# A change to a kernel

A Trainium2 kernel in Tile. Each change is traced through the code before it is run; then its result is given, and at the end why.

## The inputs

From the reference program:

~~~python
D_MODEL = 1024
BATCH = 1
SEQ = 1024
DEPTH = 2
N_CONV_LAYERS = DEPTH // 2
N_MLA_LAYERS = DEPTH - N_CONV_LAYERS
CONV_WIDTH = 3
V_HEAD_DIM = 128
N_HEADS = D_MODEL // V_HEAD_DIM
QK_NOPE_DIM = 128
QK_ROPE_DIM = 64
KV_LORA_RANK = D_MODEL // 4
Q_LORA_RANK = 3 * D_MODEL // 8
D_FF = -(-8 * D_MODEL // (3 * 256)) * 256
ROPE_THETA = 10000.0
RMS_EPS = 1e-6
Q_BLOCK = 128
kernel_name = "yoco_shortconv_mla_hybrid"
_drawn_inputs = setup_inputs
def setup_inputs(seed: int = 0) -> dict:
    key = jax.random.key(seed)
    ks = iter(jax.random.split(key, 32))
    f32 = jnp.float32
    res_scale = (2 * DEPTH) ** -0.5
    def w(shape, fan_in, extra=1.0):
        return jax.random.normal(next(ks), shape, f32) * (fan_in ** -0.5) * extra
    def gain(shape):
        return 1.0 + 0.02 * jax.random.normal(next(ks), shape, f32)
    na, nm = N_CONV_LAYERS, N_MLA_LAYERS
    x = jax.random.normal(next(ks), (BATCH, SEQ, D_MODEL), f32)
    positions = jnp.broadcast_to(jnp.arange(SEQ, dtype=jnp.int32), (BATCH, SEQ))
    return {
        "x": x,
        "positions": positions,
        "conv_norm_g": gain((na, D_MODEL)),
        "conv_w_in": w((na, D_MODEL, 3 * D_MODEL), D_MODEL),
        "conv_w": w((na, CONV_WIDTH, D_MODEL), CONV_WIDTH),
        "conv_w_out": w((na, D_MODEL, D_MODEL), D_MODEL, res_scale),
        "conv_ffn_norm_g": gain((na, D_MODEL)),
        "conv_ffn_w13": w((na, D_MODEL, 2 * D_FF), D_MODEL),
        "conv_ffn_w2": w((na, D_FF, D_MODEL), D_FF, res_scale),
        "kv_norm_g": gain((D_MODEL,)),
        "w_dkv": w((D_MODEL, KV_LORA_RANK + QK_ROPE_DIM), D_MODEL),
        "kv_latent_norm_g": gain((KV_LORA_RANK,)),
        "w_ukv": w((KV_LORA_RANK, N_HEADS * (QK_NOPE_DIM + V_HEAD_DIM)), KV_LORA_RANK),
        "mla_norm_g": gain((nm, D_MODEL)),
        "mla_w_dq": w((nm, D_MODEL, Q_LORA_RANK), D_MODEL),
        "mla_q_norm_g": gain((nm, Q_LORA_RANK)),
        "mla_w_uq": w((nm, Q_LORA_RANK, N_HEADS * (QK_NOPE_DIM + QK_ROPE_DIM)), Q_LORA_RANK),
        "mla_w_o": w((nm, N_HEADS * V_HEAD_DIM, D_MODEL), N_HEADS * V_HEAD_DIM, res_scale),
        "mla_ffn_norm_g": gain((nm, D_MODEL)),
        "mla_ffn_w13": w((nm, D_MODEL, 2 * D_FF), D_MODEL),
        "mla_ffn_w2": w((nm, D_FF, D_MODEL), D_FF, res_scale),
        "final_norm_g": gain((D_MODEL,)),
    }
def setup_inputs(seed=0):
    import zlib
    import numpy as np
    out = dict(_drawn_inputs(seed))
    spreads = {}
    factors = {'conv_norm_g': 3.21,
     'conv_ffn_norm_g': 6.997,
     'kv_norm_g': 8.0,
     'kv_latent_norm_g': 8.0,
     'mla_norm_g': 8.0,
     'mla_q_norm_g': 8.0,
     'mla_ffn_norm_g': 23.564,
     'final_norm_g': 8.724}
    for name, (base, spread) in spreads.items():
        noise = np.random.default_rng([zlib.crc32(name.encode()), seed]).standard_normal(out[name].shape)
        drawn = base * np.exp(spread * noise) if base else spread * noise
        out[name] = __import__('jax').numpy.asarray(drawn.astype(out[name].dtype))
    for name, factor in factors.items():
        out[name] = (out[name] * factor).astype(out[name].dtype)
    return out
~~~

## The kernel

This version passes the check below. Parts that the changes do not touch are left out, as marked.

~~~python
from contextlib import ExitStack
import numpy as np
import concourse.bass as bass
import concourse.tile as tile
from concourse import mybir
from concourse._compat import with_exitstack
F32 = mybir.dt.float32
F32R = mybir.dt.float32r
I32 = mybir.dt.int32
AF = mybir.ActivationFunctionType
ALU = mybir.AluOpType
AX = mybir.AxisListType
P = 128
S = 1024
D = 1024
KD = D // P
DFF = 2816
KF = DFF // P
H = 8
ROPE = 64
KVL = 256
QL = 384
EPS = 1e-6
SCALE = float((128 + ROPE) ** -0.5)
FMAX = float(np.finfo(np.float32).max)
GROUP = 3
SQ0 = 3
ATT_PS = (2, 4)
DEPTH = 2
NPT = 9
TC = {"schedule_with_timeline_sim": True}
def _parts(value, nparts, bits):
    out, rest = [], value
    for _ in range(nparts):
        e = np.floor(np.log2(abs(rest)))
        q = 2.0 ** (e - bits + 1)
        a = np.floor(rest / q) * q
        out.append(float(a))
        rest -= a
    return out
@with_exitstack
def trunk(ctx, tc, aps, out):
    nc = tc.nc
    A = aps
    const = ctx.enter_context(tc.tile_pool(name="const", bufs=1))
    slots = ctx.enter_context(tc.tile_pool(name="slots", bufs=1))
    phase = {}
    def enter(name):
        if "stack" in phase:
            phase["stack"].close()
        phase["stack"] = ExitStack()
        phase["pool"] = phase["stack"].enter_context(tc.tile_pool(name=name, bufs=1))
    def enter_psum(two, one):
        if "pstack" in phase:
            phase["pstack"].close()
        phase["pstack"] = ExitStack()
        phase["psum"] = phase["pstack"].enter_context(tc.tile_pool(name="ps", bufs=1, space=bass.MemoryType.PSUM))
        phase["ps"] = (two, one)
    small = ctx.enter_context(tc.tile_pool(name="small", bufs=2))
    dram = ctx.enter_context(tc.tile_pool(name="dram", bufs=1, space=bass.MemoryType.DRAM))
    NSLOT = 30
    def slot(name, dt=F32, shape=None):
        return slots.tile(shape or [P, S], dt, name=name, tag="act", bufs=NSLOT)
    tmp = lambda name, shape=None, dt=F32: slot(name, dt, shape)
    def raw_tile(name):
        return slots.tile([P, S], F32, name=name, tag="raw", bufs=5)
    def hi_tile(name):
        return slots.tile([P, S], F32R, name=name, tag="whi", bufs=4)
    def lo_tile(name):
        return slots.tile([P, S], F32R, name=name, tag="wlo", bufs=4)
    def pslot(name, tag, bufs, dt=F32, shape=None):
        return phase["pool"].tile(shape or [P, S], dt, name=name, tag=tag, bufs=bufs)
    def work(name, shape=None, dt=F32):
        return pslot(name, "t", 7, dt, shape or [P, S])
    def half_tile(name):
        return pslot(name, "u", 2, F32, [P, 512])
    def ps2(name):
        return phase["psum"].tile([P, S], F32, name=name, tag="ps2", bufs=phase["ps"][0])
    def ps1(name):
        return phase["psum"].tile([P, 512], F32, name=name, tag="ps1", bufs=phase["ps"][1])
    def move(dst, src):
        nc.gpsimd.dma_start(dst, src)
    def split(hi, lo, src, gain=None, eng=None):
        if gain is None:
            nc.scalar.copy(out=hi, in_=src)
            (eng or nc.vector).tensor_tensor(lo, src, hi.bitcast(F32), ALU.subtract)
        else:
            nc.scalar.activation(hi, src, AF.Copy, scale=gain)
            nc.vector.scalar_tensor_tensor(lo, src, gain, hi.bitcast(F32), ALU.mult, ALU.subtract)
    def weight(name, src, shape, parts=None):
        raw, hi, lo = raw_tile(name + "_raw"), lo_tile(name + "_hi"), lo_tile(name + "_lo")
        n = int(np.prod(shape[1:]))
        view = lambda t: t[:, :n].rearrange("p (k m) -> p k m", m=shape[2])
        if parts is not None:
            dst = raw[:, :n].rearrange("p (k h m) -> p k h m", k=parts[0], h=parts[1])
            for k in range(parts[0]):
                nc.sync.dma_start(dst[:, k], src[:, k])
        else:
            nc.sync.dma_start(view(raw), src)
        return raw, hi, lo, n, view
    def wsplit(name, src, shape, parts=None):
        raw, hi, lo, n, view = weight(name, src, shape, parts)
        split(hi[:, :n], lo[:, :n], raw[:, :n], eng=nc.gpsimd)
        return view(hi), view(lo)
    def halves_of(ps):
        return [ps[:, :512], ps[:, 512:]] if not isinstance(ps, list) else ps
    def gemm(ps, wh, wl, xh, xl, kc, first=True, last=True):
        ps = halves_of(ps)
        hs = [slice(0, 512), slice(512, S)]
        for i, k in enumerate(kc):
            st, en = first and i == 0, last and i == len(kc) - 1
            for q in range(2):
                nc.tensor.matmul(ps[q], lhsT=wh(k), rhs=xh(k)[:, hs[q]], start=st, stop=False)
            for q in range(2):
                nc.tensor.matmul(ps[q], lhsT=wh(k), rhs=xl(k)[:, hs[q]], start=False, stop=False)
            for q in range(2):
                nc.tensor.matmul(ps[q], lhsT=wl(k), rhs=xh(k)[:, hs[q]], start=False, stop=en)
    def three(ps, wh, wl, xh, xl, st, en):
        nc.tensor.matmul(ps, lhsT=wh, rhs=xh, start=st, stop=False)
        nc.tensor.matmul(ps, lhsT=wh, rhs=xl, start=False, stop=False)
        nc.tensor.matmul(ps, lhsT=wl, rhs=xh, start=False, stop=en)
    ident = const.tile([P, P], F32, name="ident")
    ones = const.tile([P, P], F32, name="ones")
    nc.vector.memset(ones, 1.0)
    vec = const.tile([P, P], F32, name="vec")
# ... lines 126 to 142 left out
    cmask = const.tile([P, P], F32, name="cmask")
    nc.gpsimd.dma_start(cmask, A["cmask"])
    def gcol(nm, k):
        return vec[:, col[nm] + k:col[nm] + k + 1]
    def square_acc(acc, src, first, new=tmp):
        if first:
            nc.scalar.activation(acc, src, AF.Square)
        else:
            sq = new("sq")
            nc.scalar.activation(sq, src, AF.Square)
            nc.vector.tensor_tensor(acc, acc, sq, ALU.add)
    def rsqrt(sums, nt, dim):
        var = small.tile([P, KD], F32, name="var")[:, :nt]
        nc.vector.tensor_scalar(var, sums, 1.0 / dim, EPS, ALU.mult, ALU.add)
        r = small.tile([P, KD], F32, name="r")[:, :nt]
        nc.scalar.activation(r, var, AF.Sqrt)
        nc.vector.reciprocal(r, r)
        e = small.tile([P, KD], F32, name="e")[:, :nt]
        nc.vector.tensor_tensor(e, r, r, ALU.mult)
        nc.vector.tensor_tensor(e, e, var, ALU.mult)
        nc.vector.tensor_scalar(e, e, -0.5, 1.5, ALU.mult, ALU.add)
        rs = small.tile([P, KD], F32, name="rs", bufs=3)[:, :nt]
        nc.vector.tensor_tensor(rs, r, e, ALU.mult)
        return rs
    def token_sums(blocks):
        sp = ps1("sp")
        for tb, parts in enumerate(blocks):
            for i, a in enumerate(parts):
                nc.tensor.matmul(sp[:, tb:tb + 1], lhsT=a, rhs=ones[:, 0:1], start=i == 0, stop=i == len(parts) - 1)
        return sp[:, :len(blocks)]
    def blocks_of(*tiles, n=4):
        return [[t[:, b * P:(b + 1) * P] for t in tiles] for b in range(n)]
    def diagonals(dg, rs, nt):
        nc.vector.tensor_tensor(dg[:, :nt * P].rearrange("p (a b) -> p a b", b=P),
                                ident.unsqueeze(1).broadcast_to([P, nt, P]),
                                rs.unsqueeze(2).broadcast_to([P, nt, P]), ALU.mult)
    def bcast(dg, n):
        out = []
        for q in range(n):
            rp = ps1("rp")
            nc.tensor.matmul(rp, lhsT=ones, rhs=dg[:, q * 512:(q + 1) * 512], start=True, stop=True)
            out.append(rp)
        return out
    def diag(new, sums, nt, dim=D):
        dg = new("dg")[:, :nt * P]
        diagonals(dg, rsqrt(sums, nt, dim), nt)
        return dg
    class Stream:
        def __init__(self):
            self.h = [None] * KD
            self.acc = None
    st = Stream()
    hd = dram.tile([KD, P, S], F32, name="hd")
    md = {"conv": dram.tile([KD, P, S], F32, name="md_conv")}
    for nm in ("f1", "f2"):
        md[nm] = dram.tile([7, KF // 2, P, 512], F32, name="md_" + nm)
        md[nm + "w"] = dram.tile([7, (KF // 2 + 1) // 2, P, S], F32, name="mw_" + nm)
    class Steps:
        def __init__(self):
            self.pe, self.pre, self.post = [], {}, {}
        def add(self, fn):
            self.pe.append(fn)
            return len(self.pe) - 1
        def before(self, n, *fns):
            self.pre.setdefault(max(n, 0), []).extend(fns)
        def after(self, n, *fns):
            self.post.setdefault(n, []).extend(fns)
        def run(self):
            end = max([len(self.pe)] + [n + 1 for n in (*self.pre, *self.post)])
            with tc.manual_schedule():
                for n in range(end):
                    for fn in self.pre.get(n, ()):
                        fn()
                    if n < len(self.pe):
                        self.pe[n]()
                    for fn in self.post.get(n, ()):
                        fn()
    class Operand:
        def __init__(self, gname):
            self.gname, self.raw, self.X, self.late = gname, {}, {}, []
        def block(self, f, t, kk, R):
            b = slot("xraw")
            for c in range(2):
                k = f * 4 + 2 * kk + c
                nc.vector.scalar_tensor_tensor(b[:, c * 512:(c + 1) * 512], st.h[k][:, t * 512:(t + 1) * 512],
                                               gcol(self.gname, k), R, ALU.mult, ALU.mult)
            self.raw.setdefault((f, t), {})[kk] = b
            return b
        def flush(self):
            while self.late:
                self.late.pop(0)()
        def part(self, name, kk, b):
            hi, lo = slot("xh", F32R), slot("xl", F32R)
            nc.scalar.copy(out=hi, in_=b)
            self.late.append(lambda: nc.vector.tensor_tensor(lo, b, hi.bitcast(F32), ALU.subtract))
            self.X.setdefault(name, {})[kk] = (hi, lo)
        def first(self, f, kk, R):
            b = self.block(f, 0, kk, R)
            self.flush()
            self.part((f, 0), kk, b)
        def sub(self, o, a, b):
            nc.vector.tensor_tensor(o, a, b, ALU.subtract)
        def second(self, new):
            B, T2 = self.raw, {}
            def t12(kk):
                self.flush()
                self.sub(B[0, 0][kk], B[0, 1][kk], B[0, 0][kk])
                T2[kk] = slot("xraw")
                self.sub(T2[kk], B[1, 1][kk], B[0, 0][kk])
                self.part("T2", kk, T2[kk])
            def t3(kk):
                self.sub(B[0, 1][kk], B[1, 1][kk], B[0, 1][kk])
                self.flush()
                self.part("T3", kk, B[0, 1][kk])
            def t1(kk):
                self.part("T1", kk, B[0, 0][kk])
            def t4(kk):
                self.sub(T2[kk], B[1, 0][kk], T2[kk])
                self.flush()
                self.part("T4", kk, T2[kk])
            def last(kk):
                self.part((1, 1), kk, B[1, 1][kk])
                self.flush()
            out = []
            for kk in range(2):
                out += [lambda kk=kk: (new(0, kk), self.flush()), lambda kk=kk: new(1, kk), lambda kk=kk: t12(kk)]
            return out + [lambda f=f, kk=kk: f(kk) for f in (t3, t1, t4, last) for kk in range(2)]
    class Quad:
        def __init__(self, wv, ca, cb, first, done):
            self.wv, self.ca, self.cb, self.first, self.done = wv, ca, cb, first, done
            self.W, self.bank = {}, {}
        def load(self, c):
            r = raw_tile("wr")
            nc.sync.dma_start(r.rearrange("p (k m) -> p k m", m=P), self.wv[:, :, c:c + P])
            return r
        def load_a(self):
            self.ra = self.load(self.ca)
        def load_b(self):
            self.rb = self.load(self.cb)
# ... lines 282 to 293 left out
        S1 = None
        def sums(self):
            self.S1 = half_tile("wsum")
            gt = nc.gpsimd.tensor_tensor
            a, b = self.ra, self.rb
            gt(self.S1, b[:, :512], b[:, 512:], ALU.add)
            gt(b[:, :512], a[:, :512], b[:, :512], ALU.subtract)
            gt(a[:, :512], self.S1, a[:, :512], ALU.subtract)
            gt(a[:, 512:], a[:, 512:], a[:, :512], ALU.subtract)
        def product(self, i, X):
            h, l, o = self.W[i]
            self.bank[i] = ps1("q")
            for c in range(4):
                xh, xl = X[c // 2]
                cs = slice(c % 2 * 512, c % 2 * 512 + 512)
                ws = slice(o + c * P, o + (c + 1) * P)
                three(self.bank[i], h[:, ws], l[:, ws], xh[:, cs], xl[:, cs], c == 0, c == 3)
        def evict(self, name):
            b = self.bank.pop(name)
            add = lambda o, a: nc.vector.tensor_tensor(o, b, a, ALU.add)
            if name == 1:
                self.C1 = work("c1")
                nc.scalar.copy(out=self.C1[:, 512:], in_=b)
            elif name == 2:
                add(self.C1[:, :512], self.C1[:, 512:])
                if self.first != AF.Copy:
                    nc.scalar.activation(self.C1[:, :512], self.C1[:, :512], self.first)
            elif name == 6:
                add(self.C1[:, 512:], self.C1[:, 512:])
            elif name == 7:
                self.C2 = work("c2")
                add(self.C2[:, :512], self.C1[:, 512:])
            elif name == 5:
                add(self.C2[:, 512:], self.C2[:, :512])
                add(self.C1[:, 512:], self.C1[:, 512:])
            elif name == 4:
                add(self.C2[:, :512], self.C2[:, :512])
            else:
                add(self.C1[:, 512:], self.C1[:, 512:])
                if self.first != AF.Copy:
                    nc.scalar.activation(self.C1[:, 512:], self.C1[:, 512:], self.first)
        def add(self, steps, op, name):
            n = steps.add(lambda: self.product(
                name, op.X[{1: (0, 0), 2: (1, 0), 6: "T2", 7: "T3", 5: "T1", 4: "T4", 3: (1, 1)}[name]]))
            steps.after(n, lambda: self.evict(name))
            if name == 3:
                steps.after(n + 1, lambda: self.done(self.C1, self.C2))
            return n
    FILL = 5
    def up(steps, quads, op):
# ... lines 344 to 360 left out
        for x in quads[2:]:
# ... lines 362 to 370 left out
            if m is None:
                m = n[x, 6] - 2
                steps.before(m - 9, x.load_a, x.load_b)
            steps.before(m - 3, x.sums)
            steps.before(n[x, 6] - 2, lambda x=x: x.pair(6, 3))
            steps.before(n[x, 7] - 2, lambda x=x: x.pair(7, 4))
            steps.before(n[x, 5] - 2, lambda x=x: x.pair(5))
        return n0
    def load_h(order):
        for n in order:
            st.h[n] = slot("h")
            nc.sync.dma_start(st.h[n], hd[n])
    def complete(n, t, final, keep=True):
        final(n, t)
        if t and keep:
            nc.sync.dma_start(hd[n], st.h[n])
    class Plain:
        def __init__(self, steps, wv, groups, x, final):
            self.ends = []
            for t in range(2):
                for cb in range(2):
                    self.product(steps, wv, groups, x, final, t, cb)
        def product(self, steps, wv, groups, x, final, t, cb):
            banks = []
            for g, ks in enumerate(groups):
                n, box = len(ks) * 512, {}
                def load(box=box, ks=ks, n=n):
                    box["raw"] = raw_tile("wp")[:, :n]
                    nc.sync.dma_start(box["raw"].rearrange("p (k m) -> p k m", m=512),
                                      wv[:, ks[0]:ks[-1] + 1, cb * 512:(cb + 1) * 512])
                def parts(box=box, n=n):
                    box["w"] = hi_tile("wp_hi")[:, :n], lo_tile("wp_lo")[:, :n]
                    split(*box["w"], box["raw"])
                for c in range(len(ks)):
                    def run(box=box, g=g, c=c, ks=ks):
                        if g == 0 and c == 0:
                            banks.extend(ps1("pl") for _ in range(4))
                        wh, wl = box["w"]
                        xh, xl = x.get(t, g, c)
                        for q in range(4):
                            ws = slice(c * 512 + q * P, c * 512 + (q + 1) * P)
                            three(banks[q], wh[:, ws], wl[:, ws], xh, xl, g == 0 and c == 0,
                                  g == len(groups) - 1 and c == len(ks) - 1)
                    s = steps.add(run)
                    if c == 0:
                        steps.before(s - 7, load)
                        steps.before(s - 2, parts)
                        if cb == 0:
                            x.prepare(steps, s, t, g)
            self.ends.append(s)
            def evict(q):
                n = cb * 4 + q
                hv = st.h[n][:, t * 512:(t + 1) * 512]
                nc.vector.tensor_tensor(hv, hv, banks[q], ALU.add)
                complete(n, t, final)
            for q in range(4):
                steps.after(s + (q if not (t and cb) else 0), lambda q=q: evict(q))
    class Streamed:
        def __init__(self, m, groups, start):
            self.m, self.groups, self.start, self.p = m, groups, start, {}
        def prepare(self, steps, s, t, g):
            box, ks = {}, self.groups[g]
            def load():
                box["x"] = slot("m")
                nc.sync.dma_start(box["x"].rearrange("p (k t) -> p k t", k=len(ks)),
                                  self.m[ks[0]:ks[-1] + 1, :, t * 512:(t + 1) * 512].rearrange("k p t -> p k t"))
            def parts():
                self.p[t, g] = slot("mh", F32R), slot("ml", F32R)
                split(*self.p[t, g], box["x"])
            steps.before(max(s - 8, self.start + 1) if g == len(self.groups) - 1 else s - 8, load)
            steps.before(s - 2, parts)
        def get(self, t, g, c):
            return [x[:, c * 512:(c + 1) * 512] for x in self.p[t, g]]
    class Kept:
        def __init__(self, O, groups):
            self.O, self.groups = O, groups
        def prepare(self, *a):
            pass
        def get(self, t, g, c):
            return [x[:, t * 512:(t + 1) * 512] for x in self.O[self.groups[g][c] - self.groups[0][0]]]
    SEVEN = (
        (((1, 0), (1, 1), 1), ((0, 0),), ((1, 0, 1), (1, 1, -1))),
# ... lines 453 to 459 left out
    LAST = {(1, 0): 2, (0, 0): 4, (0, 1): 5, (1, 1): 6}
    class Down:
        def __init__(self, steps, m, ws, nk, w, final, keep=True):
            self.m, self.ws, self.half, self.final, self.keep = m, ws, nk // 2, final, keep
            self.groups = [list(range(a, min(a + 2, self.half))) for a in range(0, self.half, 2)]
            self.wv = w.rearrange("(k p) n -> p k n", p=P)
            self.ends = []
            for i in range(7):
                self.product(steps, i)
        def product(self, steps, i):
            wb, mb, outs = SEVEN[i]
            banks = []
            for g, ks in enumerate(self.groups):
                n = len(ks) * 512
                box = {}
                def load_m(box=box, ks=ks, n=n):
                    box["m"] = slot("m")[:, :n]
                    nc.sync.dma_start(box["m"].rearrange("p (k t) -> p k t", t=512),
                                      self.m[i, ks[0]:ks[-1] + 1].rearrange("k p t -> p k t"))
                def load_w(box=box, g=g, ks=ks, n=n):
                    r = box["w"] = raw_tile("w2")[:, :n]
                    if len(wb) == 3:
                        nc.sync.dma_start(r, self.ws[i, g][:, :n])
                    else:
                        (cb, kb), = wb
                        k = kb * self.half + ks[0]
                        nc.sync.dma_start(r.rearrange("p (k m) -> p k m", m=512),
                                          self.wv[:, k:k + len(ks), cb * 512:(cb + 1) * 512])
                def parts(box=box, n=n):
                    for key in ("m", "w"):
                        hi, lo = hi_tile(key + "p_hi")[:, :n], lo_tile(key + "p_lo")[:, :n]
                        split(hi, lo, box[key])
                        box[key + "p"] = (hi, lo)
                for c, k in enumerate(ks):
                    def run(box=box, c=c, g=g, k=k):
                        if k == 0:
                            banks.extend(ps1("dn") for _ in range(4))
                        (mh, ml), (wh, wl) = box["mp"], box["wp"]
                        cs = slice(c * 512, (c + 1) * 512)
                        for q in range(4):
                            ws = slice(c * 512 + q * P, c * 512 + (q + 1) * P)
                            three(banks[q], wh[:, ws], wl[:, ws], mh[:, cs], ml[:, cs], k == 0, k == self.half - 1)
                    s = steps.add(run)
                    if c == 0:
                        if i == 0 and g == 0:
                            self.start = s
                            steps.before(s, lambda: load_h((4, 5, 6, 7, 0, 1, 2, 3)))
                        steps.before(max(s - 8, self.start + 2) if g == len(self.groups) - 1 else s - 8, load_m)
                        steps.before(s - 7, load_w)
                        steps.before(s - 2, parts)
            self.ends.append(s)
            todo = [(q, *o) for q in range(4) for o in outs]
            def evict(q, cb, t, sign):
                hv = st.h[cb * 4 + q][:, t * 512:(t + 1) * 512]
                nc.vector.tensor_tensor(hv, hv, banks[q], ALU.add if sign > 0 else ALU.subtract)
                if LAST[cb, t] == i:
                    complete(cb * 4 + q, t, self.final, self.keep)
            for j, o in enumerate(todo):
                steps.after(s + (j // 2 if i < 6 else 0), lambda o=o: evict(*o))
    class Norm:
        def __init__(self):
            self.sq = [[], []]
        def add(self, n, t):
            sq = work("nsq")[:, :512]
            nc.scalar.activation(sq, st.h[n][:, t * 512:(t + 1) * 512], AF.Square)
            a = self.sq[t]
            a.append(sq)
            if len(a) > 2 and not (t and n > 4):
                nc.vector.tensor_tensor(a[0], a[0], a.pop(1), ALU.add)
        def sums(self, t):
            return token_sums(blocks_of(*self.sq[t]))
    class Boundary:
        def __init__(self, gname):
            self.op, self.norm = Operand(gname), Norm()
        def first(self, steps, n, at):
            def R():
                self.R0 = work("R0")[:, :512]
                nc.scalar.copy(out=self.R0, in_=bcast(self.d, 1)[0])
            steps.before(n, lambda: setattr(self, "d", diag(half_tile, self.norm.sums(0), 4)))
            steps.before(n + 1, R)
            for m, (f, kk) in zip(at, ((0, 0), (0, 1), (1, 0), (1, 1))):
                steps.before(m, lambda f=f, kk=kk: self.op.first(f, kk, self.R0))
            steps.before(at[-1], self.op.flush)
        def second(self, steps, n):
            steps.before(n + 2, lambda: setattr(self, "d", diag(half_tile, self.norm.sums(1), 4)))
            steps.before(n + 4, lambda: setattr(self, "R1", bcast(self.d, 1)[0]))
            todo = self.op.second(lambda f, kk: self.op.block(f, 1, kk, self.R1))
            for m, fn in zip((4, 4, 5, 6, 7, 8, 9, 10, 11, 11, 12, 13, 14, 15), todo):
                steps.before(n + m, fn)
    x2 = A["x"].rearrange("a b c -> (a b) c")
    w_in = A["conv_w_in"].rearrange("a k n -> (a k) n").rearrange("(k p) n -> p k n", p=P)
    kept = {}
    def conv_pair(j):
        def done(c1, c2):
            nc.vector.tensor_tensor(c1, c1, c2, ALU.mult)
            cw = lambda k: gcol("conv_w", k * KD + j)
            c = slot("conv")
            nc.vector.tensor_scalar(c, c1, cw(2), None, ALU.mult)
            for k in (1, 2):
                nc.vector.scalar_tensor_tensor(c[:, k:], c1[:, :S - k], cw(2 - k), c[:, k:], ALU.mult, ALU.add)
            kept[j] = c
        return Quad(w_in, (KD + j) * P, (2 * KD + j) * P, AF.Copy, done)
    def gate_pair(j):
        def done(c1, c2):
            for i, c in ((j, c1), (j + 1, c2)):
                y = kept[i]
                nc.vector.tensor_tensor(y, y, c, ALU.mult)
                nc.sync.dma_start(md["conv"][i], y)
        return Quad(w_in, j * P, (j + 1) * P, AF.Copy, done)
    conv_quads = [f(*a) for j in range(0, KD, 2) for f, a in ((conv_pair, (j,)), (conv_pair, (j + 1,)), (gate_pair, (j,)))]
    steps = Steps()
    xt = [None] * KD
    xop = Operand("conv_norm_g")
    xs, xsum = {}, small.tile([P, KD], F32, name="xsum")
    def load_x(tb):
        xt[tb] = slot("xt")
        nc.sync.dma_start(xt[tb], x2[tb * P:(tb + 1) * P, :])
    def start():
        for tb in range(4):
            load_x(tb)
        conv_quads[0].load_a()
        for tb in range(4, KD):
            load_x(tb)
        st.h = [slot("h") for _ in range(KD)]
    def squares(hh):
        for tb in range(4 * hh, 4 * hh + 4):
            nc.scalar.activation(work("sq"), xt[tb], AF.Square, accum_out=xsum[:, tb:tb + 1])
        xs[hh] = rsqrt(xsum[:, 4 * hh:4 * hh + 4], 4, D)
    def gains():
        vps = ps1("vps")
        nc.tensor.transpose(vps[:, :r0], vrows[:r0, :], ident[:r0, :r0])
        nc.vector.tensor_copy(vec[:, :r0], vps[:, :r0])
    def scaled(hh):
        for tb in range(4):
            r, x = xs[hh][:, tb:tb + 1], xt[4 * hh + tb]
            if tb % 2:
                nc.scalar.activation(x, x, AF.Copy, scale=r)
            else:
                nc.vector.tensor_scalar(x, x, r, None, ALU.mult)
    def turn(pt, hh, tb, k):
        nc.tensor.transpose(pt[:, tb * P:(tb + 1) * P], xt[4 * hh + tb][:, k * P:(k + 1) * P], ident)
    def turned(hh):
        pts = [ps1("xps") for _ in range(KD)]
        for tb in range(4):
            for k in range(KD):
                turn(pts[k], hh, tb, k)
        return pts
    def chunk(hh, k):
        pt = ps1("xps")
        for tb in range(4):
            turn(pt, hh, tb, k)
        return pt
    def first_x():
        for k, pt in enumerate(turned(0)):
            nc.vector.tensor_copy(st.h[k][:, :512], pt)
        squares(0)
        gains()
        scaled(0)
    def first_parts():
# ... lines 619 to 632 left out
        xop.flush()
    def raw_x(ks):
        for k in ks:
            nc.scalar.copy(out=st.h[k][:, 512:], in_=chunk(1, k))
            nc.sync.dma_start(hd[k], st.h[k])
    def second_block(f, kk):
        b = slot("xraw")
        for c in range(2):
            k = f * 4 + 2 * kk + c
            nc.scalar.activation(b[:, c * 512:(c + 1) * 512], chunk(1, k), AF.Copy, scale=gcol("conv_norm_g", k))
        xop.raw.setdefault((f, 1), {})[kk] = b
# ... lines 644 to 650 left out
    for m, fn in zip((5, 5, 5, 6, 6, 7, 9, 10, 11, 11, 12, 13, 14, 15), xop.second(second_block)):
        steps.before(m, fn)
    def ffn_quads(w13, m):
        wv = w13.rearrange("a k n -> (a k) n").rearrange("(k p) n -> p k n", p=P)
        first = {}
        def store(i, j, t):
            nc.sync.dma_start(m[i, j], t)
        def one(j):
            def done(c1, c2):
                nc.vector.tensor_tensor(c1, c1, c2, ALU.mult)
                if j < KF // 2:
                    first[0] = c1
                    return
                j0, c0 = j - KF // 2, first.pop(0)
                (b00, b01), (b10, b11) = [(c[:, :512], c[:, 512:]) for c in (c0, c1)]
                store(0, j0, b00)
                store(1, j0, b11)
                s, tt = work("msum"), nc.vector.tensor_tensor
                tt(s[:, :512], b00, b11, ALU.add)
                store(3, j0, s[:, :512])
                tt(s[:, 512:], b10, b11, ALU.add)
                store(4, j0, s[:, 512:])
                s = work("msum")
                tt(s[:, :512], b01, b11, ALU.subtract)
                store(5, j0, s[:, :512])
                tt(b10, b10, b00, ALU.subtract)
                store(2, j0, b10)
                tt(b01, b00, b01, ALU.add)
                store(6, j0, b01)
            return Quad(wv, j * P, DFF + j * P, AF.Silu, done)
        return [one(j + f) for j in range(KF // 2) for f in (0, KF // 2)]
    def weight_sums(steps, n0, w, out):
        wv, half = w.rearrange("(k p) n -> p k n", p=P), KF // 2
        todo = [(i, g) for i in range(7) if len(SEVEN[i][0]) == 3 for g in range((half + 1) // 2)]
        for j, (i, g) in enumerate(todo):
            ks, box = list(range(2 * g, min(2 * g + 2, half))), {}
            def load(i=i, ks=ks, box=box):
                box["t"] = []
                for cb, kb in SEVEN[i][0][:2]:
                    t = slot("ws")[:, :len(ks) * 512]
                    k = kb * half + ks[0]
                    nc.sync.dma_start(t.rearrange("p (k m) -> p k m", m=512),
                                      wv[:, k:k + len(ks), cb * 512:(cb + 1) * 512])
                    box["t"].append(t)
            def add(i=i, box=box):
                a, b = box["t"]
                nc.gpsimd.tensor_tensor(a, a, b, ALU.add if SEVEN[i][0][2] > 0 else ALU.subtract)
            def store(i=i, g=g, ks=ks, box=box):
                nc.sync.dma_start(out[i, g][:, :len(ks) * 512], box["t"][0])
            n = n0 + 20 + 9 * j // 2
# ... lines 701 to 708 left out
    pl = Plain(steps, kp(flat(A["conv_w_out"])), pairs(0, KD), Streamed(md["conv"], pairs(0, KD), n0), bd.norm.add)
# ... lines 710 to 714 left out
    rd = dram.tile([2, P, S], F32, name="rd")
    def tables(hh):
        ts, box = slice(hh * 512, (hh + 1) * 512), {}
# ... lines 718 to 721 left out
        lim = 3.1415925
        def load():
            a, b = slot("rot"), slot("rot")
            box.update(ang=a[:, :512], k1=a[:, 512:], k2=b[:, :512], x=b[:, 512:])
            if hh == 0:
                nc.sync.dma_start(invf, A["invf"])
            nc.sync.dma_start(box["x"].bitcast(I32), A["positions"][:, ts].broadcast_to([P, 512]))
        def begin():
            nc.vector.tensor_copy(box["ang"], box["x"].bitcast(I32))
            nc.vector.tensor_scalar(box["ang"], box["ang"], invf, None, ALU.mult)
        def rnd(k, f):
            nc.vector.tensor_scalar(box[k], box["ang"], f, magic, ALU.mult, ALU.add)
            nc.vector.tensor_scalar(box[k], box[k], -magic, None, ALU.add)
        def sub(k, part):
            nc.vector.scalar_tensor_tensor(box["ang"], box[k], -part, box["ang"], ALU.mult, ALU.add)
# ... lines 737 to 752 left out
    invf = const.tile([P, 1], F32, name="invf")
    st.xh, st.xl = [None] * KD, [None] * KD
# ... lines 755 to 774 left out
    def parts_done(n, t):
        if n >= 4 and t:
            raw_parts(n, t)
    dn = Down(steps, md["f1"], md["f1w"], KF, flat(A["conv_ffn_w2"]), parts_done)
    e = dn.ends
    for j, fn in enumerate(tables(0) + tables(1)):
# ... lines 781 to 787 left out
    class Latent:
        def __init__(self, wsrc, gname, eng, dup=False):
            self.wsrc, self.gname, self.eng, self.dup = wsrc, gname, eng, dup
        def load(self):
            self.raw = raw_tile("wlat")
            self.m = ROPE if self.dup else P
            nc.sync.dma_start(self.raw[:, :KD * self.m].rearrange("p (k m) -> p k m", m=self.m), self.wsrc)
        def gain(self):
            g = vec[:, col[self.gname]:col[self.gname] + KD].unsqueeze(2)
            v = self.raw[:, :KD * self.m].rearrange("p (k m) -> p k m", m=self.m)
            self.eng.tensor_tensor(v, v, g.broadcast_to([P, KD, self.m]), ALU.mult)
        def parts(self):
            hi, lo = self.hi, self.lo = hi_tile("wl_hi"), lo_tile("wl_lo")
            if not self.dup:
                return split(hi, lo, self.raw, eng=self.eng)
            w4 = self.raw[:, :512].rearrange("p (k q f) -> p k q f", q=2, f=32)
            hv = hi.rearrange("p (k q r f) -> p k q r f", q=2, r=2, f=32)
            lv = lo.rearrange("p (k q r f) -> p k q r f", q=2, r=2, f=32)
            for r in range(2):
                for q in range(2):
                    split(hv[:, :, q, r, :], lv[:, :, q, r, :], w4[:, :, q, :], eng=self.eng)
        def run(self, kk):
            if kk == 0:
                self.ps = [ps1("ps_l"), ps1("ps_l")]
            for k in (2 * kk, 2 * kk + 1):
                ws = slice(k * P, (k + 1) * P)
                for q in range(2):
                    ts = slice(q * 512, (q + 1) * 512)
                    three(self.ps[q], self.hi[:, ws], self.lo[:, ws], st.xh[k][:, ts], st.xl[k][:, ts], k == 0, k == KD - 1)
        def prepare(self, steps, s):
            steps.before(s - 9, self.load)
            steps.before(s - 6, self.gain)
            steps.before(s - 3, self.parts)
    V, G = nc.vector, nc.gpsimd
# ... lines 822 to 835 left out
    def r_sums():
        a = rsq["acc"]
        b = blocks_of(a, n=KD)
        for tb in range(4):
            b[4 + tb] += [sq[:, tb * P:(tb + 1) * P] for sq in rsq["late"]]
        lat["d"] = diag(work, token_sums(b), KD)
    def r_bcast():
        lat["R"] = work("R")
        for q, rp in enumerate(bcast(lat["d"], 2)):
            nc.scalar.copy(out=lat["R"][:, q * 512:(q + 1) * 512], in_=rp)
    def lat_evict(x):
        x.t = slot("lat")
        for q in range(2):
            c = slice(q * 512, (q + 1) * 512)
            nc.vector.tensor_tensor(x.t[:, c], x.ps[q], lat["R"][:, c], ALU.mult)
        x.sq = work("lsq")
        nc.scalar.activation(x.sq, x.t, AF.Square)
    def lat_sums(xs_, dim):
        lat["d"] = diag(work, token_sums(blocks_of(*[x.sq for x in xs_], n=KD)), KD, dim)
    def lat_bcast():
        lat["R2"] = bcast(lat["d"], 2)
    def lat_part(x, gname, i, new):
        for q, rp in enumerate(lat["R2"]):
            c = slice(q * 512, (q + 1) * 512)
            nc.vector.tensor_tensor(x.t[:, c], x.t[:, c], rp, ALU.mult)
        x.p = new(0), new(1)
        split(*x.p, x.t, gcol(gname, i))
    def cq_tile(i):
        return slots.tile([P, S], F32R, name="cq", tag="raw", bufs=5)
# ... lines 865 to 878 left out
    def kr_evict():
        kr_t["t"] = slot("krt")
        for q in range(2):
            c = slice(q * 512, (q + 1) * 512)
            nc.vector.tensor_tensor(kr_t["t"][:, c], kr_.ps[q], lat["R"][:, c], ALU.mult)
# ... lines 884 to 892 left out
    def rope(dst, src):
        cosT, sinT = rot["cos"], rot["sin"]
        t = tmp("rt")
        nc.vector.tensor_tensor(t[0:64], src[64:128], sinT[64:128], ALU.mult)
        nc.vector.tensor_tensor(t[64:128], src[0:64], sinT[0:64], ALU.mult)
        nc.vector.tensor_tensor(dst, src, cosT, ALU.mult)
        nc.gpsimd.tensor_tensor(dst, dst, t, ALU.add)
# ... lines 900 to 903 left out
    KH, KL = slot("KH", F32R), slot("KL", F32R)
# ... lines 905 to 911 left out
    od = dram.tile([H, 2, P, S], F32R, name="od")
    Kt, Vt, Qt = {}, {}, {}
    def make_k(h):
        wh, wl = wsplit("wk", w_ukv[:, :, h, 0:P], [P, 2, P])
        ps = ps2("ps_k")
        gemm(ps, lambda k: wh[:, k, :], lambda k: wl[:, k, :], lambda k: ch[k], lambda k: cl[k], range(2))
        kh, kl = slot("kh", F32R), slot("kl", F32R)
        split(kh, kl, ps)
        Kt[h] = (kh, kl)
    def make_v(h):
        wh, wl = wsplit("wv", w_ukv[:, :, h:h + 2, P:2 * P], [P, 2, 2 * P], (2, 2))
# ... lines 923 to 936 left out
    def make_q(h):
        wh, wl = wsplit("wqn", w_uq[:, :, h, 0:P], [P, 3, P])
        ps = ps2("ps_q")
        gemm(ps, lambda k: wh[:, k, :], lambda k: wl[:, k, :], lambda k: qh[k], lambda k: ql[k], range(3))
        a, b = slot("qnh", F32R), slot("qnl", F32R)
        split(a, b, ps)
        Qt.setdefault(h, {}).update(h=a, l=b)
# ... lines 944 to 948 left out
        ps = ps2("ps_q")
# ... lines 950 to 962 left out
    def scores(K, Q, qb):
        kw = (qb + 1) * P
        ps = ps2("ps_s") if kw > 512 else ps1("ps_s1")
# ... lines 966 to 972 left out
        mx = small.tile([P, 1], F32, name="mx", bufs=4)
# ... lines 974 to 976 left out
        rsum = small.tile([P, 1], F32, name="rsum", bufs=4)
# ... lines 978 to 981 left out
    def pv(V, i, pa, pb, h):
        nb = 2 * i + 2
        o = ps1("ps_pv")
        PT = []
        for kb in range(0, nb, 2):
            pt = hi_tile("pt")
# ... lines 988 to 1025 left out
    def load_o(k, hi, lo):
        move(hi, od[k, 0])
        move(lo, od[k, 1])
        return hi, lo
# ... lines 1030 to 1050 left out
    for h in range(H):
# ... lines 1052 to 1057 left out
        else:
            r_ = lambda: slot("oth", F32R)
            O0 = [load_o(k, r_(), r_() if k < 3 else cq_tile(4 - k)) for k in range(5)]
            O1 = [load_o(5, r_(), r_())] + [Od[6], Od[7]]
            jobs = [lambda n=n: project_o(O0, 0, (n,)) for n in range(KD)]
# ... lines 1063 to 1077 left out
    steps = Steps()
    bd = Boundary("mla_ffn_norm_g")
    pl = Plain(steps, kp(flat(A["mla_w_o"])), pairs(5, H), Kept(O1, pairs(5, H)), bd.norm.add)
    e = pl.ends
    bd.first(steps, e[1] + 4, (e[1] + 5, e[1] + 6, e[1] + 6, e[1] + 7))
    bd.second(steps, e[3] + 1)
    n0 = up(steps, ffn_quads(A["mla_ffn_w13"], md["f2"]), bd.op)
    weight_sums(steps, n0, flat(A["mla_ffn_w2"]), md["f2w"])
    fnorm = Norm()
    def finish(n, t):
        fnorm.add(n, t)
        hv = st.h[n][:, t * 512:(t + 1) * 512]
        if t and n >= 4:
            nc.vector.tensor_scalar(hv, hv, gcol("final_norm_g", n), None, ALU.mult)
        else:
            nc.scalar.activation(hv, hv, AF.Copy, scale=gcol("final_norm_g", n))
    rows, turns = {}, {}
    def out_rows(t):
        rows[t] = rsqrt(fnorm.sums(t), 4, D)
    def out_turn(tb, q):
        pt = turns[tb, q] = ps1("fps")
        for k in range(4):
            nc.tensor.transpose(pt[:, k * P:(k + 1) * P], st.h[4 * q + k][:, tb * P:(tb + 1) * P], ident)
    def out_store(tb, q):
        o, r = work("o")[:, :512], rows[tb // 4][:, tb % 4:tb % 4 + 1]
        pt = turns.pop((tb, q))
        if (tb + q) % 2 == 0:
            nc.scalar.activation(o, pt, AF.Copy, scale=r)
        else:
            nc.vector.tensor_scalar(o, pt, r, None, ALU.mult)
        nc.sync.dma_start(out[tb * P:(tb + 1) * P, q * 512:(q + 1) * 512], o)
    dn = Down(steps, md["f2"], md["f2w"], KF, flat(A["mla_ffn_w2"]), finish, keep=False)
    e = dn.ends
    steps.before(e[4] + 5, lambda: out_rows(0))
    for tb in range(4):
        for q in range(2):
            steps.before(e[4] + 6 + 2 * tb + q, lambda tb=tb, q=q: (out_turn(tb, q), out_store(tb, q)))
    for tb in range(4, KD):
        steps.before(e[6] - 6 + tb - 4, lambda tb=tb: out_turn(tb, 0))
    late = [lambda tb=tb: out_turn(tb, 1) for tb in range(4, KD)]
    stores = [lambda tb=tb, q=q: out_store(tb, q) for q in range(2) for tb in range(4, KD)]
    steps.after(e[6], lambda: out_rows(1), *late, *stores)
    steps.run()
    phase["stack"].close()
    phase["pstack"].close()
_INS = ["x", "positions", "conv_norm_g", "conv_w_in", "conv_w", "conv_w_out", "conv_ffn_norm_g", "conv_ffn_w13",
        "conv_ffn_w2", "kv_norm_g", "w_dkv", "kv_latent_norm_g", "w_ukv", "mla_norm_g", "mla_w_dq", "mla_q_norm_g",
        "mla_w_uq", "mla_w_o", "mla_ffn_norm_g", "mla_ffn_w13", "mla_ffn_w2", "final_norm_g"]
def _constants():
    i = np.arange(P)
    return {
        "ident": np.eye(P, dtype=np.float32),
        "cmask": np.where(i[None, :] <= i[:, None], FMAX, -FMAX).astype(np.float32),
        "invf": np.tile((10000.0 ** (-np.arange(0, ROPE, 2) / ROPE)).astype(np.float32), 4).reshape(P, 1),
    }
def kernel(**inputs):
# ... lines 1134 to 1137 left out
    for name, a in [(n, inputs[n]) for n in _INS] + list(_constants().items()):
        a = np.ascontiguousarray(a)
        arrays[f"in_{name}_dram"] = a
        aps[name] = nc.dram_tensor(f"in_{name}_dram", a.shape, mybir.dt.from_np(a.dtype), kind="ExternalInput").ap()
    out = nc.dram_tensor("out_0_dram", (1, S, D), F32, kind="ExternalOutput").ap()
# ... lines 1143 to 1147 left out
~~~

## The check

Each version is built for the chip and then run in the instruction-level simulator with its race detector on. The run must end, and the outputs must be finite and agree with the reference within bounds. A version can fail by a data race, a semaphore race, a deadlock, NaN or inf, wrong values, a read of memory that it has not written, or a refusal by the build. The simulator fills memory that was never written with NaN and refuses most reads of bytes that still belong to an earlier tile. Tile gives a tile its slot at its first write; tiles of one tag take their slots in the order in which the code first writes them, while other ready work may be reordered; a deadlock over slots is found when the kernel is built.

## Change 1, to the kernel above

~~~diff
--- before.py
+++ after.py
@@ -391,7 +391,7 @@
                 for cb in range(2):
                     self.product(steps, wv, groups, x, final, t, cb)
         def product(self, steps, wv, groups, x, final, t, cb):
-            banks = []
+            banks, tail = [], []
             for g, ks in enumerate(groups):
                 n, box = len(ks) * 512, {}
                 def load(box=box, ks=ks, n=n):
@@ -401,22 +401,26 @@
                 def parts(box=box, n=n):
                     box["w"] = hi_tile("wp_hi")[:, :n], lo_tile("wp_lo")[:, :n]
                     split(*box["w"], box["raw"])
+                def one(c, q, box=box, g=g, ks=ks):
+                    if not banks:
+                        banks.extend(ps1("pl") for _ in range(4))
+                    wh, wl = box["w"]
+                    xh, xl = x.get(t, g, c)
+                    ws = slice(c * 512 + q * P, c * 512 + (q + 1) * P)
+                    three(banks[q], wh[:, ws], wl[:, ws], xh, xl, g == 0 and c == 0,
+                          g == len(groups) - 1 and c == len(ks) - 1)
+                s = len(steps.pe)
+                steps.before(s - 7, load)
+                steps.before(s - 2, parts)
+                if cb == 0:
+                    x.prepare(steps, s, t, g)
+                if t and cb and g >= len(groups) - 2:
+                    tail += [lambda q, c=c, one=one: one(c, q) for c in range(len(ks))]
+                    continue
                 for c in range(len(ks)):
-                    def run(box=box, g=g, c=c, ks=ks):
-                        if g == 0 and c == 0:
-                            banks.extend(ps1("pl") for _ in range(4))
-                        wh, wl = box["w"]
-                        xh, xl = x.get(t, g, c)
-                        for q in range(4):
-                            ws = slice(c * 512 + q * P, c * 512 + (q + 1) * P)
-                            three(banks[q], wh[:, ws], wl[:, ws], xh, xl, g == 0 and c == 0,
-                                  g == len(groups) - 1 and c == len(ks) - 1)
-                    s = steps.add(run)
-                    if c == 0:
-                        steps.before(s - 7, load)
-                        steps.before(s - 2, parts)
-                        if cb == 0:
-                            x.prepare(steps, s, t, g)
+                    s = steps.add(lambda c=c, one=one: [one(c, q) for q in range(4)])
+            for q in range(4 if tail else 0):
+                s = steps.add(lambda q=q: [fn(q) for fn in tail])
             self.ends.append(s)
             def evict(q):
                 n = cb * 4 + q
@@ -424,7 +428,7 @@
                 nc.vector.tensor_tensor(hv, hv, banks[q], ALU.add)
                 complete(n, t, final)
             for q in range(4):
-                steps.after(s + (q if not (t and cb) else 0), lambda q=q: evict(q))
+                steps.after(s - 3 + q if tail else s + q, lambda q=q: evict(q))
     class Streamed:
         def __init__(self, m, groups, start):
             self.m, self.groups, self.start, self.p = m, groups, start, {}
@@ -468,7 +472,7 @@
                 self.product(steps, i)
         def product(self, steps, i):
             wb, mb, outs = SEVEN[i]
-            banks = []
+            banks, tail = [], []
             for g, ks in enumerate(self.groups):
                 n = len(ks) * 512
                 box = {}
@@ -490,23 +494,27 @@
                         hi, lo = hi_tile(key + "p_hi")[:, :n], lo_tile(key + "p_lo")[:, :n]
                         split(hi, lo, box[key])
                         box[key + "p"] = (hi, lo)
-                for c, k in enumerate(ks):
-                    def run(box=box, c=c, g=g, k=k):
-                        if k == 0:
-                            banks.extend(ps1("dn") for _ in range(4))
-                        (mh, ml), (wh, wl) = box["mp"], box["wp"]
-                        cs = slice(c * 512, (c + 1) * 512)
-                        for q in range(4):
-                            ws = slice(c * 512 + q * P, c * 512 + (q + 1) * P)
-                            three(banks[q], wh[:, ws], wl[:, ws], mh[:, cs], ml[:, cs], k == 0, k == self.half - 1)
-                    s = steps.add(run)
-                    if c == 0:
-                        if i == 0 and g == 0:
-                            self.start = s
-                            steps.before(s, lambda: load_h((4, 5, 6, 7, 0, 1, 2, 3)))
-                        steps.before(max(s - 8, self.start + 2) if g == len(self.groups) - 1 else s - 8, load_m)
-                        steps.before(s - 7, load_w)
-                        steps.before(s - 2, parts)
+                def one(c, q, box=box, ks=ks):
+                    if not banks:
+                        banks.extend(ps1("dn") for _ in range(4))
+                    k = ks[c]
+                    (mh, ml), (wh, wl) = box["mp"], box["wp"]
+                    cs, ws = slice(c * 512, (c + 1) * 512), slice(c * 512 + q * P, c * 512 + (q + 1) * P)
+                    three(banks[q], wh[:, ws], wl[:, ws], mh[:, cs], ml[:, cs], k == 0, k == self.half - 1)
+                s = len(steps.pe)
+                if i == 0 and g == 0:
+                    self.start = s
+                    steps.before(s, lambda: load_h((4, 5, 6, 7, 0, 1, 2, 3)))
+                steps.before(max(s - 8, self.start + 2) if g == len(self.groups) - 1 else s - 8, load_m)
+                steps.before(s - 7, load_w)
+                steps.before(s - 2, parts)
+                if i == 6 and g >= len(self.groups) - 2:
+                    tail += [lambda q, c=c, one=one: one(c, q) for c in range(len(ks))]
+                    continue
+                for c in range(len(ks)):
+                    s = steps.add(lambda c=c, one=one: [one(c, q) for q in range(4)])
+            for q in range(4 if tail else 0):
+                s = steps.add(lambda q=q: [fn(q) for fn in tail])
             self.ends.append(s)
             todo = [(q, *o) for q in range(4) for o in outs]
             def evict(q, cb, t, sign):
@@ -515,7 +523,7 @@
                 if LAST[cb, t] == i:
                     complete(cb * 4 + q, t, self.final, self.keep)
             for j, o in enumerate(todo):
-                steps.after(s + (j // 2 if i < 6 else 0), lambda o=o: evict(*o))
+                steps.after(s - 3 + o[0] if tail else s + j // 2, lambda o=o: evict(*o))
     class Norm:
         def __init__(self):
             self.sq = [[], []]
@@ -524,7 +532,7 @@
             nc.scalar.activation(sq, st.h[n][:, t * 512:(t + 1) * 512], AF.Square)
             a = self.sq[t]
             a.append(sq)
-            if len(a) > 2 and not (t and n > 4):
+            if len(a) > 1:
                 nc.vector.tensor_tensor(a[0], a[0], a.pop(1), ALU.add)
         def sums(self, t):
             return token_sums(blocks_of(*self.sq[t]))
@@ -541,10 +549,10 @@
                 steps.before(m, lambda f=f, kk=kk: self.op.first(f, kk, self.R0))
             steps.before(at[-1], self.op.flush)
         def second(self, steps, n):
-            steps.before(n + 2, lambda: setattr(self, "d", diag(half_tile, self.norm.sums(1), 4)))
-            steps.before(n + 4, lambda: setattr(self, "R1", bcast(self.d, 1)[0]))
+            steps.before(n + 1, lambda: setattr(self, "d", diag(half_tile, self.norm.sums(1), 4)))
+            steps.before(n + 3, lambda: setattr(self, "R1", bcast(self.d, 1)[0]))
             todo = self.op.second(lambda f, kk: self.op.block(f, 1, kk, self.R1))
-            for m, fn in zip((4, 4, 5, 6, 7, 8, 9, 10, 11, 11, 12, 13, 14, 15), todo):
+            for m, fn in zip((3, 3, 4, 5, 6, 7, 8, 9, 10, 10, 11, 12, 13, 14), todo):
                 steps.before(n + m, fn)
     x2 = A["x"].rearrange("a b c -> (a b) c")
     w_in = A["conv_w_in"].rearrange("a k n -> (a k) n").rearrange("(k p) n -> p k n", p=P)
@@ -1087,16 +1095,15 @@
     def finish(n, t):
         fnorm.add(n, t)
         hv = st.h[n][:, t * 512:(t + 1) * 512]
-        if t and n >= 4:
-            nc.vector.tensor_scalar(hv, hv, gcol("final_norm_g", n), None, ALU.mult)
-        else:
-            nc.scalar.activation(hv, hv, AF.Copy, scale=gcol("final_norm_g", n))
+        nc.scalar.activation(hv, hv, AF.Copy, scale=gcol("final_norm_g", n))
     rows, turns = {}, {}
     def out_rows(t):
         rows[t] = rsqrt(fnorm.sums(t), 4, D)
-    def out_turn(tb, q):
-        pt = turns[tb, q] = ps1("fps")
-        for k in range(4):
+    def out_turn(tb, q, ks=range(4)):
+        if (tb, q) not in turns:
+            turns[tb, q] = ps1("fps")
+        pt = turns[tb, q]
+        for k in ks:
             nc.tensor.transpose(pt[:, k * P:(k + 1) * P], st.h[4 * q + k][:, tb * P:(tb + 1) * P], ident)
     def out_store(tb, q):
         o, r = work("o")[:, :512], rows[tb // 4][:, tb % 4:tb % 4 + 1]
@@ -1114,9 +1121,9 @@
             steps.before(e[4] + 6 + 2 * tb + q, lambda tb=tb, q=q: (out_turn(tb, q), out_store(tb, q)))
     for tb in range(4, KD):
         steps.before(e[6] - 6 + tb - 4, lambda tb=tb: out_turn(tb, 0))
-    late = [lambda tb=tb: out_turn(tb, 1) for tb in range(4, KD)]
-    stores = [lambda tb=tb, q=q: out_store(tb, q) for q in range(2) for tb in range(4, KD)]
-    steps.after(e[6], lambda: out_rows(1), *late, *stores)
+    early, late = [[lambda tb=tb, ks=ks: out_turn(tb, 1, ks) for tb in range(4, KD - 1)] for ks in (range(3), (3,))]
+    stores = [[lambda tb=tb, q=q: out_store(tb, q) for tb in range(4, KD)] for q in range(2)]
+    steps.after(e[6], *early, lambda: out_rows(1), *late, *stores[0], lambda: out_turn(KD - 1, 1), *stores[1])
     steps.run()
     phase["stack"].close()
     phase["pstack"].close()
~~~

### Trace

1. The hunks in order.
- `Plain.product`: for `t and cb` the last two groups leave the chunk-major steps and go into `tail`, run as four steps, one per bank q. Evictions move to `s - 3 + q`. Touches tags "raw" (5), "whi" (4), "wlo" (4), "ps1".
- `Down.product`: the same for `i == 6` and the last two groups. Touches "act" (`slot("m")`), "raw", "whi", "wlo", "ps1".
- `Norm.add`: folds each new square at once (`len(a) > 1`); tag "t" (7).
- `Boundary.second`: all offsets one step earlier.
- `finish`: always the ScalarE Copy with a gain.
- `out_turn`: takes `ks` and reuses an open "fps" tile.
- The final `steps.after(e[6], ...)`: reordered turns and stores; tags "ps1" and "t".

2. Step count in Down. `KF = DFF // P` = 22, so `half` = 11 and the groups are [0,1], [2,3], [4,5], [6,7], [8,9], [10]. For i < 6 the `s = len(steps.pe)` taken before the adds equals the old `s` at `c == 0`, so products 0 to 5 keep their load, parts and eviction positions (`s + j // 2` with an empty tail). For i = 6 with first step B: g = 0..3 take B..B+7. At g = 4, `s` = B+8 and `continue` adds no step. At g = 5, `s` is again B+8. The tail steps are B+8..B+11, so e[6] = B+11, one later than the old B+10.

3. Placement of the tail parts in Down. Both g = 4 and g = 5 register `steps.before(s - 2, parts)` at B+6, in that order. In the old code g = 5 stood at s = B+10 with its parts at B+8. Each `parts` runs `for key in ("m", "w")` and takes one `hi_tile` and one `lo_tile` per key: two "whi" and two "wlo" tiles per group. Both tags have `bufs=4`, so two groups fill them.

4. Live tiles by hand, old code, "whi". pre[B+4]: parts of g3 (two tiles), while g2 runs at B+4 and B+5 (two tiles); g1 ended at B+3. Four live. pre[B+6]: parts of g4, g2 ended at B+5, g3 is live. Four again. pre[B+8]: parts of g5, g3 ended at B+7. For this product's own tiles the count agrees with `bufs=4` exactly and leaves no spare slot.

5. Live tiles, new code. pre[B+6] writes g4's two hi tiles into the slots freed by g2, then g5's two hi tiles. At that point g3's pair is still to be read by the matmuls of steps B+6 and B+7, and g4's pair by B+8..B+11. In the written order that is six tiles against four slots. g5's `nc.scalar.copy(out=hi, in_=src)` has to wait for the release of g3's tiles, which follows the matmuls of step B+7.

6. Does that wait close a cycle? The g3 matmuls are on TensorE and read g3's parts, written at pre[B+4], ahead of the blocked copy. Their banks were taken at step B by `banks.extend(ps1("dn") ...)`. So TensorE needs nothing from ScalarE or VectorE that was written after pre[B+6], unless one of its own earlier-queued instructions does. `Steps.run` traces everything under `with tc.manual_schedule():`. The Trainium skill does not say how that block assigns slots. What the code shows is a first write placed in the manual order before the instructions that release its slot.

7. TensorE work placed between the blocked copy and step B+7. In the second FFN, `steps.before(e[6] - 6 + tb - 4, out_turn(tb, 0))` gives B+5, B+6, B+7, B+8 for tb = 4..7. These were registered after Down, so at B+6 they follow both parts. They read `st.h[0..3][:, 512:]`, completed by `LAST[0, 1]` = 5. Product 5 ends at e[5] = B-1, with evictions at `s + j // 2`. With one or two outputs per bank that is at most post[B+2], before pre[B+6]. The "fps" slots: the t = 0 turns run from e[4]+6 = B-6 to B+1, and each is stored at once. The turns therefore do not depend on the blocked copies; four "dn" banks plus four "fps" tiles make eight banks by B+8. With per-engine queues alone, TensorE reaches B+7, frees g3 and lets g5's split go on. Under a strict walk of the manual order, the write at pre[B+6] finds no free slot and its releasers come later.

8. Plain, last product, conv output. `pairs` and the groups are in left-out lines; n = `len(ks) * 512` must fit `[P, S]`, so groups have at most two chunks, four groups for KD = 8. With first step B: g0 at B, B+1; g1 at B+2, B+3; g2 and g3 both get s = B+4, parts at B+2. Each takes one "whi" and one "wlo" tile: g1, g2 and g3 live makes three of four. Loads of g2 and g3 both fall at B-3; "raw" then holds g0 (split at B-2), g1 (loaded B-5), g2, g3, with the previous product's last raw split at B-4: four of five. This fits. In the MLA Plain both groups are tail; `if not banks` allocates at the first tail step, start is `g == 0 and c == 0` for each q in its own bank, and stop is on the last chunk.

9. Raw tiles in Down. `load_w` of g4 and g5 both fall at B+1. Live then: g2 (loaded B-3, split B+2), g3 (loaded B-1, split B+4), g4, g5: four of five from this class. `load_m` of both moves to B; some of the other "act" tenants are in left-out lines.

10. Evictions. Bank q gets its stop matmul in tail step `s - 3 + q`, and its eviction is in the post of the same step. PSUM read by VectorE of a bank TensorE has finished; the dependency is traced in order.

11. `Norm.add`. `a.pop(1)` folds the new square into `a[0]`, leaving one tile; `token_sums` then has one part with start and stop both true. In `finish` the Square and the in-place Copy are both on ScalarE, read before write, tracked through the tile. `Boundary.second` is called with `e[3] + 1`, so the sums sit at e[3]+2, after the last `bd.norm.add` in post[e[3]].

12. The final list in post[e[6]]. `evict` for q = 3 was registered first, so bank 3 is freed. Live "ps1": four `turns[tb, 0]`, three `turns[tb, 1]` from `early`, then "sp": eight. `late` transposes write columns 384..511 of the open banks; fp32 transposes each write their own columns once. `stores[0]` frees four banks before `out_turn(7, 1)`. The PSUM `bufs` of this phase is in left-out lines.

13. Weighing. Steps 8 to 12 close without a data or value fault. The one count that breaks a constant is step 5, of the counts made in this trace: six "whi" and six "wlo" tiles against four, met in the `conv_ffn_w2` Down at i = 6, with the releasing matmuls written after the waiting write inside a manual schedule. Counting that product's own tiles alone, the old code never exceeded four there. Step 7 leaves room for a mere stall, so the fault is likely and not certain. The forecast is a deadlock over slots, found at the build.

Verdict before the run: it deadlocks (chance of passing: 33 in 100).

### Result

The version passed the check. It also gave the right result on a Trainium2 chip.

## Why change 1 passed

A near version deadlocked:

~~~text
DeadlockException: Deadlock detected!
Tile sp_17251 (needed by I-17252, InstMatmult from kernel.py::171) is waiting for a slot of tag 'ps1' of pool 'ps' (bufs=8); all of that tag's slots are held by fps_17107, fps_17140, fps_17157, fps_17174, fps_17235, fps_17239, fps_17243, fps_17247.
If the tiles on a line above must be live at the same time, raise bufs= for their tag or give some of them another tag.
  line 1150, in kernel: with tile.TileContext(nc, **TC) as tc:
~~~

From that version to this one:

~~~diff
--- before.py
+++ after.py
@@ -1122,7 +1122,7 @@
     for tb in range(4, KD):
         steps.before(e[6] - 6 + tb - 4, lambda tb=tb: out_turn(tb, 0))
-    late = [lambda tb=tb, ks=ks: out_turn(tb, 1, ks) for ks in (range(3), (3,)) for tb in range(4, KD)]
-    stores = [lambda tb=tb, q=q: out_store(tb, q) for q in range(2) for tb in range(4, KD)]
-    steps.after(e[6], *late[:4], lambda: out_rows(1), *late[4:], *stores)
+    early, late = [[lambda tb=tb, ks=ks: out_turn(tb, 1, ks) for tb in range(4, KD - 1)] for ks in (range(3), (3,))]
+    stores = [[lambda tb=tb, q=q: out_store(tb, q) for tb in range(4, KD)] for q in range(2)]
+    steps.after(e[6], *early, lambda: out_rows(1), *late, *stores[0], lambda: out_turn(KD - 1, 1), *stores[1])
     steps.run()
     phase["stack"].close()
~~~

The tightest place is the final list `steps.after(e[6], *early, lambda: out_rows(1), *late, *stores[0], ...)`. The message gives tag 'ps1' `bufs=8`. At post[e[6]] the "dn" banks are evicted. The four `turns[tb, 0]` are live, and `early` opens three more over `range(4, KD - 1)`, which makes seven. `ps1("sp")` in `token_sums` takes the eighth. `stores[0]` then frees four slots before `out_turn(KD - 1, 1)`.

The deciding rule, from the code and the message: a wait for a slot deadlocks when every release of that tag depends on the waiting tile, or, in a manual schedule, on instructions written after the waiting one on its own engine. In the near version `late[:4]` opened four q = 1 tiles. Eight "fps" tiles then held all slots, as the message lists for `sp_17251`. Every `out_store` that frees one reads `rows[tb // 4]`, here `rows[1]`, which needs "sp". That is a true cycle, found at the build, so no program resulted.

The six "whi" and six "wlo" tiles against `bufs=4` in `Down` only stall. g3's tiles are released by matmuls at B+6 and B+7, which read parts written at pre[B+4] and need nothing from g5's split. The chip run of this version also gave the right result.

The trace in hindsight. Step 13 went wrong: "The one count that breaks a constant is step 5". The count of six against four is right, but it rests on step 7's "Under a strict walk of the manual order, the write at pre[B+6] finds no free slot". That assumed, unchecked, that a release written later cannot serve a waiting write. Step 7 had already traced the dependencies: "TensorE reaches B+7, frees g3 and lets g5's split go on". No cycle, so a stall. The evidence is that this version was built and passed. The code before the change does not show the pattern in its final list: there the last read of "sp", in `rsqrt`, is written before `late`, so eight "fps" tiles met eight slots. Step 12 counted eight at the real risk correctly. In step 8 the count omits g0, read at B and B+1 and released by pre[B+2]; three stands. Step 9 says that `load_m` of both groups moves to B, but g4's load stood at B already; only g5's moves, from B+2.

To carry over. When a change keeps more tiles of one tag live than `bufs`, check whether the instructions that release a slot depend on the tile that waits, or in a manual schedule on instructions written after the waiting one on its own engine; here only that dependency ("fps" stores needing "sp") deadlocked, while an excess count with independent releasers only stalled.
